# Rebalanced weight slices around the scan and attention, a relocated wait on the scan output, and layer-norm statistics taken inside the expert passes

A Trainium2 kernel in raw Bass, reviewed for correctness before it was run.

## The reference

~~~python
import math
import jax, jax.numpy as jnp
from jax import lax
import numpy as np
D_MODEL = 1024
BATCH = 1
SEQ = 256
DEPTH = 1
CHUNK = 64
SWA_HEADS = 16
SWA_KV_HEADS = 4
SWA_HEAD_DIM = 64
SWA_WINDOW = 128
SWA_WIN_CHUNKS = SWA_WINDOW // CHUNK
GDN_HEADS = 8
GDN_DK = 128
GDN_DV = 128
CONV_K = 4
N_GROUPS = 4
EXPERTS_PER_GROUP = 8
N_EXPERTS = N_GROUPS * EXPERTS_PER_GROUP
TOP_K = 2
D_EXPERT = 256
PLE_DIM = 256
LN_EPS = 1e-5
NORM_EPS = 1e-6
NEG_INF = -1e30
DN_ALPHA = (2 * DEPTH) ** 0.25
DN_BETA = (8 * DEPTH) ** -0.25
A_Q = SWA_HEADS * SWA_HEAD_DIM
A_KV = SWA_KV_HEADS * SWA_HEAD_DIM
B_QK = GDN_HEADS * GDN_DK
B_V = GDN_HEADS * GDN_DV
B_QKV = 2 * B_QK + B_V
SPLIT_SIZES = (A_Q, A_KV, A_KV, B_QKV, B_V, GDN_HEADS, GDN_HEADS, D_MODEL, D_MODEL)
IN_WIDTH = sum(SPLIT_SIZES)
kernel_name = 'hybrid_swa_sink_gdn_hmoe_deepnorm_block'
def layer_norm(x, g, b):
    xf = x.astype(jnp.float32)
    mu = jnp.mean(xf, axis=-1, keepdims=True)
    xc = xf - mu
    var = jnp.mean(xc * xc, axis=-1, keepdims=True)
    y = xc * lax.rsqrt(var + LN_EPS) * g.astype(jnp.float32) + b.astype(jnp.float32)
    return y.astype(x.dtype)
def l2norm(x):
    return x * lax.rsqrt(jnp.sum(x * x, axis=-1, keepdims=True) + NORM_EPS)
def swa_sink_attention(q, k, v, sink):
    B, T = q.shape[0], q.shape[1]
    n_c = T // CHUNK
    G = SWA_HEADS // SWA_KV_HEADS
    W = SWA_WIN_CHUNKS
    qc = q.reshape(B, n_c, CHUNK, SWA_KV_HEADS, G, SWA_HEAD_DIM)
    kc = k.reshape(B, n_c, CHUNK, SWA_KV_HEADS, SWA_HEAD_DIM)
    vc = v.reshape(B, n_c, CHUNK, SWA_KV_HEADS, SWA_HEAD_DIM)
    pad = ((0, 0), (W - 1, 0), (0, 0), (0, 0), (0, 0))
    kp = jnp.pad(kc, pad)
    vp = jnp.pad(vc, pad)
    kb = jnp.concatenate([kp[:, w:w + n_c] for w in range(W)], axis=2)
    vb = jnp.concatenate([vp[:, w:w + n_c] for w in range(W)], axis=2)
    slot_chunk = jnp.arange(W * CHUNK)[None, :] // CHUNK
    valid = (jnp.arange(n_c)[:, None] + slot_chunk - (W - 1)) >= 0
    s = jnp.einsum('bcqhgd,bckhd->bchgqk', qc, kb, preferred_element_type=jnp.float32)
    s = s * (SWA_HEAD_DIM ** -0.5)
    s = jnp.where(valid[None, :, None, None, None, :], s, NEG_INF)
    sk = sink.astype(jnp.float32).reshape(SWA_KV_HEADS, G)[None, None, :, :, None, None]
    m = jnp.maximum(jnp.max(s, axis=-1, keepdims=True), sk)
    pr = jnp.exp(s - m)
    den = jnp.sum(pr, axis=-1, keepdims=True) + jnp.exp(sk - m)
    pr = (pr / den).astype(v.dtype)
    o = jnp.einsum('bchgqk,bckhd->bcqhgd', pr, vb)
    return o.reshape(B, T, SWA_HEADS * SWA_HEAD_DIM)
def causal_short_conv(x, w):
    C = x.shape[-1]
    y = lax.conv_general_dilated(x, w[:, None, :].astype(x.dtype), window_strides=(1,),
                                 padding=[(CONV_K - 1, 0)],
                                 dimension_numbers=('NWC', 'WIO', 'NWC'),
                                 feature_group_count=C)
    return jax.nn.silu(y)
def gated_delta_rule(q, k, v, g, beta):
    B, T, H, dk = q.shape
    dv = v.shape[-1]
    n_c = T // CHUNK
    def chunks(a):
        return a.reshape(B, n_c, CHUNK, H, -1).transpose(0, 3, 1, 2, 4)
    q = chunks(q) * (dk ** -0.5)
    k = chunks(k)
    v = chunks(v)
    g = g.reshape(B, n_c, CHUNK, H).transpose(0, 3, 1, 2)
    beta = beta.reshape(B, n_c, CHUNK, H).transpose(0, 3, 1, 2)
    gc = jnp.cumsum(g, axis=-1)
    tril = jnp.tril(jnp.ones((CHUNK, CHUNK), dtype=bool))
    strict = jnp.tril(jnp.ones((CHUNK, CHUNK), dtype=bool), -1)
    diff = gc[..., :, None] - gc[..., None, :]
    decay = jnp.where(tril, jnp.exp(jnp.where(tril, diff, 0.0)), 0.0)
    k_beta = k * beta[..., None]
    L = jnp.where(strict, jnp.einsum('bhnid,bhnjd->bhnij', k_beta, k) * decay, 0.0)
    eye = jnp.eye(CHUNK, dtype=jnp.float32)
    t_inv = lax.linalg.triangular_solve(eye + L, jnp.broadcast_to(eye, L.shape),
                                        left_side=True, lower=True, unit_diagonal=True)
    u = jnp.einsum('bhnij,bhnjd->bhnid', t_inv, v * beta[..., None])
    w = jnp.einsum('bhnij,bhnjd->bhnid', t_inv, k_beta * jnp.exp(gc)[..., None])
    a_intra = jnp.where(tril, jnp.einsum('bhnid,bhnjd->bhnij', q, k) * decay, 0.0)
    q_dec = q * jnp.exp(gc)[..., None]
    k_dec = k * jnp.exp(gc[..., -1:] - gc)[..., None]
    g_last = jnp.exp(gc[..., -1])
    def step(S, inp):
        w_c, u_c, qd_c, kd_c, a_c, gl_c = inp
        v_new = u_c - w_c @ S
        o_c = qd_c @ S + a_c @ v_new
        S = S * gl_c[..., None, None] + jnp.swapaxes(kd_c, -1, -2) @ v_new
        return S, o_c
    mv = lambda a: jnp.moveaxis(a, 2, 0)
    xs = (mv(w), mv(u), mv(q_dec), mv(k_dec), mv(a_intra), jnp.moveaxis(g_last, 2, 0))
    S0 = jnp.zeros((B, H, dk, dv), jnp.float32)
    _, o = lax.scan(step, S0, xs)
    return o.transpose(1, 0, 3, 2, 4).reshape(B, T, H, dv)
def gated_deltanet(qkv, z, beta_logit, a_logit, conv_w, a_log, dt_bias, norm_g):
    B, T = qkv.shape[0], qkv.shape[1]
    out_dtype = qkv.dtype
    h = causal_short_conv(qkv, conv_w).astype(jnp.float32)
    q = l2norm(h[..., :B_QK].reshape(B, T, GDN_HEADS, GDN_DK))
    k = l2norm(h[..., B_QK:2 * B_QK].reshape(B, T, GDN_HEADS, GDN_DK))
    v = h[..., 2 * B_QK:].reshape(B, T, GDN_HEADS, GDN_DV)
    g = -jnp.exp(a_log.astype(jnp.float32)) * jax.nn.softplus(
        a_logit.astype(jnp.float32) + dt_bias.astype(jnp.float32))
    beta = jax.nn.sigmoid(beta_logit.astype(jnp.float32))
    o = gated_delta_rule(q, k, v, g, beta)
    o = o * lax.rsqrt(jnp.mean(o * o, axis=-1, keepdims=True) + NORM_EPS) * norm_g.astype(jnp.float32)
    o = o * jax.nn.silu(z.astype(jnp.float32)).reshape(B, T, GDN_HEADS, GDN_DV)
    return o.reshape(B, T, B_V).astype(out_dtype)
def hierarchical_moe(h, w_rg, b_rg, w_re, b_re, w_gate, w_up, w_down):
    B, T, D = h.shape
    hf = h.reshape(-1, D)
    n_tok = hf.shape[0]
    g_logit = (hf @ w_rg + b_rg).astype(jnp.float32)
    g_prob = jax.nn.softmax(g_logit, axis=-1)
    g_val, g_idx = lax.top_k(g_prob, 1)
    e_logit = (hf @ w_re + b_re).astype(jnp.float32).reshape(n_tok, N_GROUPS, EXPERTS_PER_GROUP)
    e_logit = jnp.take_along_axis(e_logit, g_idx[:, :, None], axis=1)[:, 0]
    e_prob = jax.nn.softmax(e_logit, axis=-1)
    top_w, top_i = lax.top_k(e_prob, TOP_K)
    top_w = top_w / jnp.sum(top_w, axis=-1, keepdims=True)
    expert_id = g_idx * EXPERTS_PER_GROUP + top_i
    weights = g_val * top_w
    combine = jnp.sum(jax.nn.one_hot(expert_id, N_EXPERTS, dtype=jnp.float32) * weights[..., None], axis=1)
    combine = combine.astype(hf.dtype)
    out = jnp.zeros_like(hf)
    for e in range(N_EXPERTS):
        he = jax.nn.silu(hf @ w_gate[e]) * (hf @ w_up[e])
        out = out + combine[:, e:e + 1] * (he @ w_down[e])
    return out.reshape(B, T, D)
def setup_inputs(seed: int = 0) -> dict:
    key = jax.random.key(seed)
    ks = jax.random.split(key, 32)
    L = DEPTH
    f32 = jnp.float32
    def nrm(k, shape, fan_in, scale=1.0):
        return jax.random.normal(k, shape, f32) * (scale * fan_in ** -0.5)
    def gain(k, shape):
        return 1.0 + 0.02 * jax.random.normal(k, shape, f32)
    def bias(k, shape):
        return 0.01 * jax.random.normal(k, shape, f32)
    x = jax.random.normal(ks[0], (BATCH, SEQ, D_MODEL), f32)
    p = jax.random.normal(ks[1], (DEPTH, BATCH, SEQ, PLE_DIM), f32)
    w_in = nrm(ks[2], (L, D_MODEL, IN_WIDTH), D_MODEL)
    attn_sink = 0.5 * jax.random.normal(ks[3], (L, SWA_HEADS), f32)
    conv_w = nrm(ks[4], (L, CONV_K, B_QKV), CONV_K)
    a_log = jnp.log(jax.random.uniform(ks[5], (L, GDN_HEADS), f32, minval=1.0, maxval=16.0))
    dt = jnp.exp(jax.random.uniform(ks[6], (L, GDN_HEADS), f32)
                 * (math.log(0.1) - math.log(0.001)) + math.log(0.001))
    dt_bias = dt + jnp.log(-jnp.expm1(-dt))
    gdn_norm_g = gain(ks[7], (L, GDN_DV))
    w_branch_a = nrm(ks[8], (L, A_Q, D_MODEL), A_Q, DN_BETA)
    w_branch_b = nrm(ks[9], (L, B_V, D_MODEL), B_V, DN_BETA)
    w_out = nrm(ks[10], (L, D_MODEL, D_MODEL), D_MODEL, DN_BETA)
    ln1_g = gain(ks[11], (L, D_MODEL))
    ln1_b = bias(ks[12], (L, D_MODEL))
    w_route_group = nrm(ks[13], (L, D_MODEL, N_GROUPS), D_MODEL)
    b_route_group = bias(ks[14], (L, N_GROUPS))
    w_route_expert = nrm(ks[15], (L, D_MODEL, N_EXPERTS), D_MODEL)
    b_route_expert = bias(ks[16], (L, N_EXPERTS))
    w_exp_gate = nrm(ks[17], (L, N_EXPERTS, D_MODEL, D_EXPERT), D_MODEL)
    w_exp_up = nrm(ks[18], (L, N_EXPERTS, D_MODEL, D_EXPERT), D_MODEL)
    w_exp_down = nrm(ks[19], (L, N_EXPERTS, D_EXPERT, D_MODEL), D_EXPERT, DN_BETA)
    w_ple_gate = nrm(ks[20], (L, D_MODEL, D_MODEL), D_MODEL)
    b_ple_gate = bias(ks[21], (L, D_MODEL))
    w_ple_proj = nrm(ks[22], (L, PLE_DIM, D_MODEL), PLE_DIM, DN_BETA)
    ln2_g = gain(ks[23], (L, D_MODEL))
    ln2_b = bias(ks[24], (L, D_MODEL))
    return {'x': x, 'p': p, 'w_in': w_in, 'attn_sink': attn_sink, 'conv_w': conv_w,
            'a_log': a_log, 'dt_bias': dt_bias, 'gdn_norm_g': gdn_norm_g,
            'w_branch_a': w_branch_a, 'w_branch_b': w_branch_b, 'w_out': w_out,
            'ln1_g': ln1_g, 'ln1_b': ln1_b,
            'w_route_group': w_route_group, 'b_route_group': b_route_group,
            'w_route_expert': w_route_expert, 'b_route_expert': b_route_expert,
            'w_exp_gate': w_exp_gate, 'w_exp_up': w_exp_up, 'w_exp_down': w_exp_down,
            'w_ple_gate': w_ple_gate, 'b_ple_gate': b_ple_gate, 'w_ple_proj': w_ple_proj,
            'ln2_g': ln2_g, 'ln2_b': ln2_b}
def reference(x, p, w_in, attn_sink, conv_w, a_log, dt_bias, gdn_norm_g,
              w_branch_a, w_branch_b, w_out, ln1_g, ln1_b,
              w_route_group, b_route_group, w_route_expert, b_route_expert,
              w_exp_gate, w_exp_up, w_exp_down,
              w_ple_gate, b_ple_gate, w_ple_proj, ln2_g, ln2_b):
    B, T, _ = x.shape
    split_points = np.cumsum(SPLIT_SIZES)[:-1].tolist()
    h = x
    for i in range(DEPTH):
        proj = h @ w_in[i]
        qa, ka, va, qkv_b, z_b, beta_logit, a_logit, gate_a, gate_b = jnp.split(proj, split_points, axis=-1)
        ya = swa_sink_attention(qa.reshape(B, T, SWA_HEADS, SWA_HEAD_DIM),
                                ka.reshape(B, T, SWA_KV_HEADS, SWA_HEAD_DIM),
                                va.reshape(B, T, SWA_KV_HEADS, SWA_HEAD_DIM),
                                attn_sink[i])
        yb = gated_deltanet(qkv_b, z_b, beta_logit, a_logit, conv_w[i], a_log[i], dt_bias[i], gdn_norm_g[i])
        merged = jax.nn.sigmoid(gate_a) * (ya @ w_branch_a[i]) + jax.nn.sigmoid(gate_b) * (yb @ w_branch_b[i])
        h = layer_norm(DN_ALPHA * h + merged @ w_out[i], ln1_g[i], ln1_b[i])
        ffn = hierarchical_moe(h, w_route_group[i], b_route_group[i], w_route_expert[i], b_route_expert[i],
                               w_exp_gate[i], w_exp_up[i], w_exp_down[i])
        ple = jax.nn.sigmoid(h @ w_ple_gate[i] + b_ple_gate[i]) * (p[i] @ w_ple_proj[i])
        h = layer_norm(DN_ALPHA * h + ffn + ple, ln2_g[i], ln2_b[i])
    return h
_drawn_inputs = setup_inputs
def setup_inputs(seed=0):
    import zlib
    import numpy as np
    out = dict(_drawn_inputs(seed))
    spreads = {}
    factors = {'attn_sink': 60.761,
     'gdn_norm_g': 32.944,
     'ln1_b': 4.647,
     'b_route_group': 22.204,
     'b_route_expert': 7.131,
     'b_ple_gate': 200.0,
     'ln2_g': 24.537,
     'ln2_b': 48.139,
     'w_branch_a': 2.79,
     'ln1_g': 2.67}
    for name, (base, spread) in spreads.items():
        noise = np.random.default_rng([zlib.crc32(name.encode()), seed]).standard_normal(out[name].shape)
        drawn = base * np.exp(spread * noise) if base else spread * noise
        out[name] = __import__('jax').numpy.asarray(drawn.astype(out[name].dtype))
    for name, factor in factors.items():
        out[name] = (out[name] * factor).astype(out[name].dtype)
    return out
~~~

## The kernel before

This version passed the check below.

Parts that the change does not touch are left out, as marked.

~~~python
import math
from contextlib import ExitStack
import concourse.bass as bass
from concourse import mybir
from concourse.alu_op_type import AluOpType as ALU
F32 = mybir.dt.float32
F32R = mybir.dt.float32r
I32 = mybir.dt.int32
U32 = mybir.dt.uint32
ACT = mybir.ActivationFunctionType
AX_X = mybir.AxisListType.X
P = 128
KB = 1024
D = 1024
T = 256
TT = T // P
KT = D // P
C = 64
NC = T // C
HALVES = (slice(0, 4), slice(4, 8))
ATT_SLICES = ((3, 2, 1), (5, 2, 2), (5, 2, 2), (5, 2, 3))
TURN_SLICES = 1
H = 8
HP = 8
KVH = 4
TAPS = 4
U = H * TT
N_EXP = 32
N_GRP = 4
EPG = N_EXP // N_GRP
F = 256
SLOTS = 64
PASSES = T // SLOTS
PLE = 256
ALPHA = 2.0 ** 0.25
LN_EPS = 1e-5
NORM_EPS = 1e-6
BIG = 1e30
W = 512
NARROW = {"ab": 1, "rt": 2}
QA, KA, VA, QB, KB_, VB, ZB, BETA, GA, GB = 0, 1024, 1280, 1536, 2560, 3584, 4608, 5632, 5648, 6672
LEAD = 5
RING = 8
CHUNK = 4
RAWS = 4
# ... lines 46 to 62 left out
def build(nc, x, p, w_in, attn_sink, conv_w, a_log, dt_bias, gdn_norm_g, w_branch_a, w_branch_b, w_out,
# ... lines 64 to 91 left out
    with ctx:
        BASE = 17 * KB
# ... lines 94 to 119 left out
        neg_a = perm("neg_a", [P, H])
        gc = perm("gc", [P, TT, H])
        to_end = perm("to_end", [P, TT, H])
        g_chunk = perm("g_chunk", [P, NC, H])
        smax = perm("smax", [P, 2, HP])
        sden = perm("sden", [P, 2, HP])
        sexp = perm("sexp", [P, 2, HP])
        o_sum = perm("o_sum", [P, TT, H])
        o_rs = perm("o_rs", [P, TT, H])
        stats = perm("stats", [P, TT, 2, 6])
        mv = perm("mv", [P, TT, 2])
        rstd = perm("rstd", [P, TT])
# ... lines 132 to 154 left out
        STREAM = (cursor[0] + 127) // 128 * 128
# ... lines 156 to 158 left out
        XT = STREAM + 64 * KB
# ... lines 160 to 180 left out
        S = area("S", [P, H, P], 40)
        R = area("R", [P, D], 44)
# ... lines 183 to 196 left out
        LT = area("LT", [P, U, C], 40)
# ... lines 198 to 219 left out
        w_dn = [at(f"w_dn{s}", [P, 2, D], F32, dn_off[s]) for s in range(4)]
        acc = at("acc", [P, TT, D], F32, XT)
        th_p = at("th_p", [P, TT, D], F32, XT + 8 * KB)
        hk_hi = area("hk_hi", [P, TT, D], 40, F32R)
# ... lines 224 to 234 left out
        psD = ctx.enter_context(nc.psum_tensor("psD", [P, 4, 512], F32))
        psX = ctx.enter_context(nc.psum_tensor("psX", [P, 4, 512], F32))
# ... lines 237 to 241 left out
        def sem(name):
            return ctx.enter_context(nc.semaphore(name))
        load_sem = [sem(f"raw_loaded{m}") for m in range(RAWS)]
        hi_ready, lo_ready, slice_used = sem("hi_ready"), sem("lo_ready"), sem("slice_used")
        block_done, block_read = sem("block_done"), sem("block_read")
        x_loaded = [sem(f"x_loaded{hf}") for hf in range(2)]
        small_loaded, bias_loaded = sem("small_loaded"), sem("bias_loaded")
        ident_ready, biases_ready, consts = sem("ident_ready"), sem("biases_ready"), sem("consts")
        tr_done, hi_made, lo_made = sem("transposed"), sem("pair_hi_made"), sem("pair_lo_made")
        vec, act_s, pool_s = sem("vector_chain"), sem("scalar_chain"), sem("pool_chain")
        def wait(eng, s, v):
            if not isinstance(v, int) or v > 0:
                eng.wait_ge(s, v)
# ... lines 255 to 283 left out
        gram, gram_read, eg_used = sem("grams"), sem("grams_read"), sem("eg_applied")
        vtr, vb_ready, ktr, kdec_ready = sem("v_turned"), sem("vb_ready"), sem("k_turned"), sem("kdec_ready")
        lev_masked, lev_prod, lev_copied, lev_join, inv_ready = (
            sem("level_masked"), sem("level_product"), sem("level_copied"), sem("level_joined"), sem("inverse_level"))
        ks_done, r_ready, vn_done, vn_ready, o_done, o_read, ds_done, s_scaled, s_ready = (
            sem("ks_done"), sem("r_ready"), sem("vn_done"), sem("vn_ready"), sem("o_done"), sem("o_read"),
            sem("ds_done"), sem("s_scaled"), sem("s_ready"))
        o_squared, o_summed, o_rs_ready, o_final = sem("o_squared"), sem("o_summed"), sem("o_rs"), sem("o_final")
        o_gated, o_squared_act = sem("o_gated"), sem("o_squared_act")
        sc_done, sc_shift, sc_exp, sc_den, pr_ready, pt_done, pt_read, pv_done, ya_hi, ya_made = (
            sem("scores_done"), sem("scores_shifted"), sem("scores_exp"), sem("scores_den"), sem("probs_ready"),
            sem("probs_turned"), sem("probs_turned_read"), sem("pv_done"), sem("ya_hi"), sem("ya_made"))
        z_th, z_norm, ax_ready, x2_loaded, ln1_loaded = (sem("z_tanh"), sem("z_norm"), sem("ax_ready"),
                                                         sem("x_again_loaded"), sem("ln1_loaded"))
        gb_ready, merged_ready = sem("gated_a_ready"), sem("merged_ready")
        ln_var, ln_rstd, ln_centred, h_ready = sem("ln_var"), sem("ln_rstd"), sem("ln_centred"), sem("h_ready")
        p_loaded, p_turned, p_hi, p_made = sem("p_loaded"), sem("p_turned"), sem("p_hi"), sem("p_made")
        pleb_loaded, ln2_loaded, pg_in, pg_th = sem("pleb_loaded"), sem("ln2_loaded"), sem("ple_in"), sem("ple_tanh")
        ple_added, hk_hi_ready, hk_ready = sem("ple_added"), sem("hk_hi_ready"), sem("hk_ready")
        rt_in, rt_exp, rt_picked, rt_cum, rt_done = (sem("route_logits"), sem("route_exp"), sem("route_picked"),
                                                     sem("route_cum"), sem("route_done"))
        gu_load = [sem(f"w_gu_loaded{s_}") for s_ in range(4)]
        dn_load = [sem(f"w_dn_loaded{s_}") for s_ in range(4)]
        quad_ready = sem("quad_selection_ready")
        sel_ready, gather_done, gath_ready, gu_done, gus_ready, t_done, silu_done, he_ready = (
            sem("sel_ready"), sem("gather_done"), sem("gathered_ready"), sem("gate_up_done"), sem("gate_up_read"),
            sem("turned_done"), sem("silu_done"), sem("hidden_ready"))
        dn_done, yhi_ready, ylo_ready, selt_done, selt_ready, sc_out, acc_added = (
            sem("down_done"), sem("y_hi_ready"), sem("y_lo_ready"), sem("sel_turned"), sem("sel_turned_read"),
            sem("scattered"), sem("acc_added"))
        stored, sink_ready, z_free, pass_shift = sem("stored"), sem("sink_ready"), sem("norm_gain_halved"), sem("pass_shift")
        o_sq = area("o_sq", [P, TT, D], 40)
        load_counts, totals = [], [0] * RAWS
        for m, (b_, _, _) in enumerate(loads):
            totals[raw_place[m]] += 32 if names[b_] == "rt" else 16
            load_counts.append(totals[raw_place[m]])
        def load_count(m):
            return load_counts[m]
        def dtb_rows():
            return dtb[:].unsqueeze(1).to_broadcast([P, TT, H])
        def neg_rows():
            return neg_a[:].unsqueeze(1).to_broadcast([P, TT, H])
        def win_slices(b, k0, n):
            name, _, _, off, wd = blocks[b]
            src = {"wa": w_branch_a, "wb": w_branch_b, "wo": w_out, "pg": w_ple_gate, "pp": w_ple_proj}.get(name, w_in)
            return src[0].rearrange("(k p) n -> p k n", p=P)[:, k0:k0 + n, off:off + wd]
        def raw_slice(j):
# ... lines 331 to 345 left out
        def _(sp):
            for hf in range(2):
                cs = slice(hf * W, (hf + 1) * W)
                sp.dma_start(x_tok[:, :, cs], x[0].rearrange("(t p) d -> p t d", p=P)[:, :, cs]
                             ).then_inc(x_loaded[hf], 16)
            def load(m):
                b, k0, n = loads[m]
# ... lines 353 to 371 left out
            for m, (b, k0, n) in enumerate(loads):
# ... lines 373 to 375 left out
                if b == last["wb"]:
                    sp.wait_ge(ds_done, NC - 1)
                    sp.dma_start(x_again[:], x[0].rearrange("(t q) d -> q t d", q=P)).then_inc(x2_loaded, 16)
                if b == last["wa"]:
                    sp.wait_ge(ya_made, NC)
                    sp.dma_start(ln1g[:], ln1_g[0:1].to_broadcast([P, D])).then_inc(ln1_loaded, 16)
                    sp.dma_start(ln1b[:], ln1_b[0:1].to_broadcast([P, D])).then_inc(ln1_loaded, 16)
# ... lines 383 to 418 left out
            with sp.If(again > 0):
                with sp.Fori(1, PASSES) as r:
                    with sp.Fori(0, N_EXP // 4) as i:
                        quad_loads(r, i)
# ... lines 423 to 427 left out
        def _(pe):
            mm, tr = nc.tensor.matmul, nc.tensor.transpose
            at_slice = [0]
            def slices_pe(n):
                for _ in range(n):
# ... lines 433 to 437 left out
                    if kt == 0:
                        if b >= 2:
                            pe.wait_ge(block_read, b - 1)
                        if act_pair == "ya":
                            pe.wait_ge(ya_made, NC)
                        elif act_pair == "p":
                            pe.wait_ge(p_made, 1)
# ... lines 445 to 494 left out
            pe.wait_ge(ident_ready, 1)
            for hf in range(2):
                pe.wait_ge(x_loaded[hf], 16)
                turn_tokens(x_tok, range(2 * hf, 2 * hf + 2))
            slices_pe(4)
            pe.wait_ge(small_loaded, 16 * 5)
# ... lines 501 to 591 left out
            def scan_a(n):
# ... lines 593 to 598 left out
                else:
                    pe.wait_ge(s_ready, n)
                    pe.wait_ge(o_read, n)
                    for h in range(H):
                        ins = mm(xbank[rows, h * P:(h + 1) * P], kbT[:, h, tok], S[:, h, :], start=True, stop=True)
# ... lines 604 to 610 left out
                rows = slice(b * C, (b + 1) * C)
                if n > 0:
                    pe.wait_ge(r_ready, n)
                for h in range(H):
                    rhs = vb[rows, t, h * P:(h + 1) * P] if n == 0 else R[rows, h * P:(h + 1) * P]
                    ins = mm(xbank[rows, h * P:(h + 1) * P], invT[rows, h * TT + t, :], rhs, start=True, stop=True)
                ins.then_inc(vn_done, 1)
            def scan_c(n):
                t, b = n // 2, n % 2
                rows = slice(b * C, (b + 1) * C)
                pe.wait_ge(vn_ready, n + 1)
                if n < NC - 1:
                    for h in range(H):
                        ins = mm(xbank[:, h * P:(h + 1) * P], kdec[rows, t, h * P:(h + 1) * P],
                                 v_new[rows, h * P:(h + 1) * P], start=True, stop=True)
                    ins.then_inc(ds_done, 1)
                for h in range(H):
                    ins = mm(xbank[rows, 1024 + h * P:1024 + (h + 1) * P], attT[rows, h * TT + t, :],
                             v_new[rows, h * P:(h + 1) * P], start=(n == 0 and h % 4 == 0), stop=True,
                             skip_group_check=True)
                ins.then_inc(o_done, 1)
            for n in range(NC):
                scan_a(n)
                slices_pe(1)
                scan_b(n)
                slices_pe(1)
                scan_c(n)
                slices_pe(1)
            def att_scores(c):
                if c == 0:
                    pe.wait_ge(block_read, kv_b + 1)
                    pe.wait_ge(o_read, NC)
                elif c == 1:
                    pe.wait_ge(lo_made, 8)
                else:
                    pe.wait_ge(ya_made, c)
                for hp in range(HP):
                    g = hp // 2
                    for hh in range(2):
                        rows = slice(hh * C, (hh + 1) * C)
                        q_ = qaT[rows, hp, c * C:(c + 1) * C]
                        o = xbank[rows, hp * P:(hp + 1) * P]
                        if c == 0:
                            ins = mm(o[:, 0:C], q_, kaT[rows, g, 0:C], start=True, stop=True)
                        elif c % 2:
                            ins = mm(o, q_, kaT[rows, g, (c - 1) * C:(c + 1) * C], start=True, stop=True)
                        else:
                            mm(o[:, 0:C], q_, kaT[rows, g, c * C:(c + 1) * C], start=True, stop=True)
                            ins = mm(o[:, C:P], q_, kaT[rows, g, (c - 1) * C:c * C], start=True, stop=True)
                ins.then_inc(sc_done, 1)
            def att_turn(c):
                kk = C if c == 0 else P
                for hp in range(HP):
                    if hp % (HP // 2) == 0:
                        pe.wait_ge(pr_ready, 2 * c + 2 * hp // HP + 1)
                    ins = tr(xbank[0:kk, 1024 + hp * P:1024 + (hp + 1) * P], pr[:, hp, 0:kk], ident[:])
                ins.then_inc(pt_done, 1)
            def att_pv(c):
                kk = C if c == 0 else P
                vt = (0, 0, 2, 1)[c]
                pe.wait_ge(pt_read, c + 1)
                for g in range(KVH):
                    for hh in range(2):
                        rows = slice(hh * C, (hh + 1) * C)
                        ins = mm(xbank[rows, 2 * g * C:(2 * g + 2) * C], va[0:kk, vt, g * C:(g + 1) * C],
                                 prT[0:kk, 2 * g:2 * g + 2, hh * C:(hh + 1) * C], start=True, stop=True)
                ins.then_inc(pv_done, 1)
            for c in range(NC):
                att_scores(c)
                slices_pe(ATT_SLICES[c][0])
                att_turn(c)
                slices_pe(ATT_SLICES[c][1])
                att_pv(c)
                slices_pe(ATT_SLICES[c][2])
                if c == 0:
                    slices_pe(TURN_SLICES)
# ... lines 687 to 690 left out
            slices_pe(wa_mid - at_slice[0])
            pe.wait_ge(ya_made, NC)
            pe.wait_ge(p_loaded, 16)
            for k in range(2):
# ... lines 695 to 722 left out
            def gather(step, part, a):
                wait(pe, gath_ready, step - 1)
                for k in range(4 * part + 2 * a, 4 * part + 2 * a + 2):
                    for t in range(TT):
# ... lines 727 to 732 left out
            def turn_sel(g, e):
# ... lines 734 to 739 left out
                ins.then_inc(selt_done, 1)
            def scatter(m, par, hf):
                pe.wait_ge(ylo_ready, 2 * m + hf + 1)
                for t in range(TT):
                    if hf:
                        pe.wait_ge(acc_added, 4 * m + 2 + t)
                    for part in (y_hi, y_lo):
                        ins = mm(psX[:, t, :], selT[:, par, t, :], part[:, hf * W:(hf + 1) * W],
                                 start=part is y_hi, stop=part is y_lo)
                    ins.then_inc(sc_out, 1)
            def expert_pair(r, i, q, first=False):
# ... lines 751 to 770 left out
                for a in range(2):
                    pe.wait_ge(gus_ready, 2 * n + a + 1)
                    if a == 0:
                        pe.wait_ge(acc_added, 4 * n + 1)
                    for f in range(4):
                        ins = mm(psX[:, a, f * C:(f + 1) * C], gus[:, a, f * P:(f + 1) * P], stack_eye[:],
# ... lines 777 to 780 left out
                pe.wait_ge(he_ready, 2 * n + 2)
                for hf in range(2):
                    for k in range(2):
                        for a in range(2):
                            if hf == 0 and k == 0:
                                pe.wait_ge(dn_load[2 * par + a], 128 * r + 32 * i + 16 * half + 16)
                            ins = mm(psX[a * C:(a + 1) * C, 2 + hf, :], he[:, a, k, :],
                                     w_dn[2 * par + a][:, k, hf * W:(hf + 1) * W], start=k == 0, stop=k == 1,
                                     skip_group_check=True)
                    ins.then_inc(dn_done, 1)
            def expert_pass(r):
# ... lines 792 to 802 left out
                with pe.Fori(1, N_EXP // 8) as i:
                    for q in range(4):
                        expert_pair(r, i, q)
                for hf in range(2):
                    scatter(16 * r + 15, 1, hf)
            expert_pass(0)
            again = pe.value_load(more[0:1, 0:1])
            with pe.If(again > 0):
                with pe.Fori(1, PASSES) as r:
                    expert_pass(r)
        @block.scalar
        def _(act):
# ... lines 815 to 825 left out
            def evacuate(b):
# ... lines 827 to 855 left out
                elif name == "pp":
                    fn(acc[:, :, n * W:(n + 1) * W], tok, ACT.Copy, scale=0.5).then_inc(block_read, 1)
                elif name in ("ga", "gb"):
                    if name == "ga" and n == 0:
# ... lines 860 to 901 left out
            act.wait_ge(small_loaded, 16 * 5)
            by_half = sink_all[:].rearrange("p (q two) -> p two q", two=2)
            for hh in range(2):
                ins = fn(sink[hh * C:(hh + 1) * C, :], by_half[hh * C:(hh + 1) * C, hh, :], ACT.Copy)
# ... lines 906 to 932 left out
            norm_rs(2)
            slices_act(8)
            norm_rs(3)
            slices_act(4)
            slices_act(4)
            act.wait_ge(grow, 1)
            act.wait_ge(z_free, 1)
            fn(eg[:], xbank[:].rearrange("p (h t) -> p h t", h=H), ACT.Exp).then_inc(eg_ready, 1)
            slices_act(4)
            act.wait_ge(dec_masked, 2)
            fn(dec_sub[:], dec_sub[:], ACT.Exp)
            fn(dec_up[:], dec_up[:], ACT.Exp).then_inc(dec_ready, 1)
            slices_act(2)
            slices_act(2)
            slices_act(2)
            slices_act(2)
            for lev in range(1, 6):
                act.wait_ge(lev_prod, lev)
                fn(prod[:], xbank[:, 0:1024].rearrange("p (u c) -> p u c", u=U), ACT.Copy).then_inc(lev_copied, 1)
                slices_act(4)
            for n in range(NC):
                t, b = n // 2, n % 2
                rows = slice(b * C, (b + 1) * C)
                slices_act(1)
                act.wait_ge(vn_done, n + 1)
                fn(v_new[rows, :], xbank[rows, 0:1024], ACT.Copy).then_inc(vn_ready, 1)
                slices_act(1)
                act.wait_ge(o_done, n + 1)
                fn(o_tok[rows, t, :], xbank[rows, 1024:2048], ACT.Copy).then_inc(o_read, 1)
                if n == NC - 1:
                    act.wait_ge(o_read, NC)
                    fn(o_sq[:, 1, :], o_tok[:, 1, :], ACT.Square).then_inc(o_squared_act, 1)
                slices_act(1)
            for c in range(NC):
                kk = C if c == 0 else P
                for i_, hv in enumerate(HALVES):
                    act.wait_ge(sc_shift, 2 * c + i_ + 1)
                    if i_ == 0:
                        fn(sexp[:, 0, :], sexp[:, 0, :], ACT.Exp)
                    fn(pr[:, hv, 0:kk], pr[:, hv, 0:kk], ACT.Exp).then_inc(sc_exp, 1)
                slices_act(ATT_SLICES[c][0])
                act.wait_ge(pt_done, c + 1)
                fn(prT[0:kk], xbank[0:kk, 1024:2048].rearrange("p (c t) -> p c t", c=HP), ACT.Copy).then_inc(pt_read, 1)
                if c == 0:
                    act.wait_ge(o_summed, 1)
                    link(fn(o_rs[:], o_sum[:], ACT.Ln, scale=1.0 / P, bias=eps_norm[:, 0:1]))
                    settle()
                    fn(o_rs[:], o_rs[:], ACT.Exp, scale=-0.5).then_inc(o_rs_ready, 1)
                slices_act(ATT_SLICES[c][1])
                act.wait_ge(pv_done, c + 1)
                fn(pairs["ya"][0][:, :, c * C:(c + 1) * C], xbank[:, 0:512].rearrange("p (c t) -> p c t", c=HP),
                   ACT.Copy).then_inc(ya_hi, 1)
                slices_act(ATT_SLICES[c][2])
                if c == 0:
                    slices_act(TURN_SLICES)
                    pair_hi("yb", 1)
# ... lines 989 to 1027 left out
            def expert_pass(r):
# ... lines 1029 to 1032 left out
                with act.Fori(0, N_EXP // 8) as i:
                    for q in range(4):
# ... lines 1035 to 1044 left out
                        take_sel(g + 1, 1 - par)
                        for hf in range(2):
                            act.wait_ge(dn_done, 2 * n + hf + 1)
                            fn(y_hi[:, hf * W:(hf + 1) * W], psX[:, 2 + hf, :], ACT.Copy,
                               scale=w_slot[:, par:par + 1]).then_inc(yhi_ready, 1)
            expert_pass(0)
            act.wait_ge(rt_done, 1)
            again = act.value_load(more[0:1, 0:1])
            with act.If(again > 0):
                with act.Fori(1, PASSES) as r:
                    expert_pass(r)
            norm_rstd(1)
        @block.vector
        def _(dve):
# ... lines 1059 to 1061 left out
            def evacuate(b):
# ... lines 1063 to 1115 left out
                elif name == "wo":
                    dve.wait_ge(block_done, b + 1)
                    dve.wait_ge(ax_ready, 1)
                    for t in range(TT):
                        link(v.scalar_tensor_tensor(h_tok[:, t, c0:c0 + W], tok[:, t, :], 0.5, x_again[:, t, c0:c0 + W],
                                                    ALU.mult, ALU.add))
                        settle()
                        link(v.bn_stats(stats[:, t, n, :], h_tok[:, t, c0:c0 + W]))
                    v.engine_nop().then_inc(block_read, 1)
                elif name == "rt":
# ... lines 1126 to 1138 left out
            def finish(b):
# ... lines 1140 to 1146 left out
                elif name == "pg":
                    dve.wait_ge(pg_th, n + 1)
                    cs = slice(n * W, (n + 1) * W)
                    link(v.scalar_tensor_tensor(acc[:, :, cs], th_p[:, :, cs], 1.0, acc[:, :, cs], ALU.add, ALU.mult))
                    settle()
                    v.scalar_tensor_tensor(acc[:, :, cs], h_tok[:, :, cs], ALPHA, acc[:, :, cs], ALU.mult, ALU.add
                                           ).then_inc(ple_added, 1)
                    if n:
                        dve.wait_ge(ple_added, 2)
                        v.engine_nop().then_inc(acc_added, 1)
            def slices_dve(n):
                for _ in range(n):
# ... lines 1159 to 1187 left out
            settle()
            v.scalar_tensor_tensor(decay_g[:], soft[:], -1.0, neg_rows(), ALU.mult, ALU.mult).then_inc(ab3, 1)
            link(v.reciprocal(beta[:], beta[:]))
            settle()
            v.tensor_scalar(beta_half[:], beta[:], 0.5, None, ALU.mult).then_inc(beta_ready, 1)
            slices_dve(4)
            dve.wait_ge(cum_done, 1)
            link(v.tensor_copy(gc[:], xbank[:, 0:16].rearrange("p (t h) -> p t h", t=TT)))
            link(v.tensor_copy(g_chunk[:], xbank[:, 32:64].rearrange("p (n h) -> p n h", n=NC)))
            settle()
            v.tensor_tensor(to_end[:], xbank[:, 16:32].rearrange("p (t h) -> p t h", t=TT), gc[:], ALU.subtract
                            ).then_inc(cum_read, 1)
            slices_dve(4)
            slices_dve(8)
            slices_dve(8)
            slices_dve(8)
            slices_dve(4)
            dve.wait_ge(brow, 1)
            dve.wait_ge(normed, 4)
            v.tensor_tensor(kbT[:], kT[:], xbank[:].rearrange("p (h t) -> p h t", h=H), ALU.mult).then_inc(kb_ready, 1)
            slices_dve(4)
            dve.wait_ge(grow, 1)
            dve.wait_ge(eg_ready, 1)
            rows_u = xbank[:].rearrange("p (u two c) -> p two u c", two=2, c=C)
            gcu = gc[:].rearrange("p t h -> p h t")
            for b in range(2):
                rows = slice(b * C, (b + 1) * C)
                gview = gc[rows].rearrange("p t h -> p h t").unsqueeze(3).to_broadcast([C, H, TT, C])
                dview = dec_sub[rows].rearrange("p (h t) c -> p h t c", t=TT)
                rview = xbank[rows, :].rearrange("p (h t two c) -> p two h t c", t=TT, two=2, c=C)[:, b]
                ins = v.tensor_tensor(dview, gview, rview, ALU.subtract)
            ins.then_inc(dec_raw, 1)
            slices_dve(4)
            dve.wait_ge(gram, 1)
            dve.wait_ge(dec_ready, 1)
            uv = lambda b0: xbank[:, b0 * 512:b0 * 512 + 1024].rearrange("p (u c) -> p u c", u=U)
            eye_u = stack_eye[:].unsqueeze(1).to_broadcast([P, U, C])
            v.tensor_tensor(LT[:], uv(0), dec_up[:], ALU.mult).then_inc(gram_read, 1)
            dve.wait_ge(gram, 2)
            v.tensor_tensor(inv[:], uv(2), dec_sub[:], ALU.mult).then_inc(gram_read, 1)
            dve.wait_ge(gram_read, 2)
            v.tensor_tensor(inv[:], eye_u, inv[:], ALU.subtract).then_inc(inv_ready, 1)
            link(v.tensor_tensor(invT[:], LT[:], level_mask[:, 0:1, :].to_broadcast([P, U, C]), ALU.mult))
            settle()
            v.tensor_tensor(invT[:], eye_u, invT[:], ALU.subtract).then_inc(inv_ready, 1)
            slices_dve(2)
            dve.wait_ge(gram, 3)
            v.tensor_tensor(attT[:], uv(0), dec_up[:], ALU.mult).then_inc(gram_read, 1)
# ... lines 1236 to 1240 left out
                                beta_half[:, t, :].unsqueeze(2).to_broadcast([P, H, P]), ALU.mult).then_inc(vb_ready, 1)
            slices_dve(2)
            dve.wait_ge(cum_exp, 1)
            for t in range(TT):
                dve.wait_ge(ktr, t + 1)
                v.tensor_tensor(kdec[:, t, :].rearrange("p (h c) -> p h c", h=H),
                                xbank[:, t * D:(t + 1) * D].rearrange("p (h c) -> p h c", h=H),
                                to_end[:, t, :].unsqueeze(2).to_broadcast([P, H, P]), ALU.mult).then_inc(kdec_ready, 1)
            slices_dve(2)
            for lev in range(1, 6):
                slices_dve(2)
                if lev < 5:
                    dve.wait_ge(lev_join, 2 * lev - 1)
                    v.tensor_tensor(inv[:], inv[:], uv(2), ALU.subtract).then_inc(inv_ready, 1)
                dve.wait_ge(lev_join, min(2 * lev, 9))
                v.tensor_tensor(invT[:], invT[:], uv(0), ALU.subtract).then_inc(inv_ready, 1)
                slices_dve(2)
            for n in range(NC):
                t, b = n // 2, n % 2
                rows = slice(b * C, (b + 1) * C)
                if n > 0:
                    dve.wait_ge(ks_done, 2 * n - 1)
                    v.tensor_tensor(R[rows, :], vb[rows, t, :], xbank[rows, 0:1024], ALU.subtract).then_inc(r_ready, 1)
                slices_dve(2)
                if n < NC - 1:
                    dve.wait_ge(ds_done, n + 1)
                    src = xbank[:, 0:1024].rearrange("p (h c) -> p h c", h=H)
                    if n == 0:
                        v.tensor_copy(S[:], src).then_inc(s_ready, 1)
                    else:
                        dve.wait_ge(s_scaled, n)
                        v.tensor_tensor(S[:], S[:], src, ALU.add).then_inc(s_ready, 1)
                slices_dve(1)
            for c in range(NC):
                kk = C if c == 0 else P
                scv = xbank[:, 0:1024].rearrange("p (c t) -> p c t", c=HP)[:, :, 0:kk]
                dve.wait_ge(sink_ready, 1)
                dve.wait_ge(sc_done, c + 1)
                if c:
                    dve.wait_ge(pt_done, c)
                    dve.wait_ge(sc_den, c)
                link(v.tensor_reduce(smax[:, 0, :], scv, AX_X, ALU.max))
                settle()
                link(v.tensor_tensor(smax[:, 1, :], smax[:, 0, :], sink[:], ALU.max))
                settle()
                link(v.tensor_tensor(sexp[:, 0, :], sink[:], smax[:, 1, :], ALU.subtract))
                settle()
                for hv in HALVES:
                    v.tensor_tensor(pr[:, hv, 0:kk], scv[:, hv], smax[:, 1, hv].unsqueeze(2).to_broadcast([P, HP // 2, kk]),
                                    ALU.subtract).then_inc(sc_shift, 1)
                slices_dve(1)
                for i_, hv in enumerate(HALVES):
                    dve.wait_ge(sc_exp, 2 * c + i_ + 1)
                    link(v.tensor_reduce(sden[:, 0, hv], pr[:, hv, 0:kk], AX_X, ALU.add))
                settle()
                link(v.tensor_tensor(sden[:, 1, :], sden[:, 0, :], sexp[:, 0, :], ALU.add))
# ... lines 1297 to 1303 left out
                if c == 0:
                    dve.wait_ge(o_squared, 1)
                    dve.wait_ge(o_squared_act, 1)
                    v.tensor_reduce(o_sum[:], o_sq[:].rearrange("p t (h c) -> p t h c", h=H), AX_X, ALU.add
                                    ).then_inc(o_summed, 1)
                slices_dve(ATT_SLICES[c][0] + ATT_SLICES[c][1] - 1)
                dve.wait_ge(ya_hi, c + 1)
                hi, lo = pairs["ya"]
                v.tensor_tensor(lo[:, :, c * C:(c + 1) * C], xbank[:, 0:512].rearrange("p (c t) -> p c t", c=HP),
                                hi[:, :, c * C:(c + 1) * C].bitcast(F32), ALU.subtract).then_inc(ya_made, 1)
                if c == 0:
                    dve.wait_ge(o_rs_ready, 1)
                    for t in range(TT):
                        dve.wait_ge(o_gated, t + 1)
                        ov = o_tok[:, t, :].rearrange("p (h c) -> p h c", h=H)
                        v.tensor_tensor(ov, ov, o_rs[:, t, :].unsqueeze(2).to_broadcast([P, H, P]), ALU.mult
                                        ).then_inc(o_final, 1)
                slices_dve(ATT_SLICES[c][2])
                if c == 0:
                    slices_dve(TURN_SLICES)
# ... lines 1324 to 1334 left out
            def layer_norm(n, src, g_, b_, ready):
                settle()
                for t in range(TT):
                    v.bn_aggr(mv[:, t, :], stats[:, t].rearrange("p q s -> p (q s)")).then_inc(ln_var, 1)
                for t in range(TT):
                    dve.wait_ge(ln_var, TT * n + t + 1)
# ... lines 1341 to 1429 left out
            def expert_pass(r):
# ... lines 1431 to 1439 left out
                if isinstance(r, int):
                    slices_dve(1)
                    finish(len(blocks) - 1)
                def add_outputs(m, hf):
                    cs = slice(hf * W, (hf + 1) * W)
                    for t in range(TT):
                        dve.wait_ge(sc_out, 4 * m + 2 * hf + t + 1)
                        dve.wait_ge(acc_added, 4 * m + 1)
                        v.tensor_tensor(acc[:, t, cs], acc[:, t, cs], psX[:, t, :], ALU.add).then_inc(acc_added, 1)
                def expert_pair(i, q, first=False):
                    par, half = q % 2, q // 2
# ... lines 1451 to 1454 left out
                        select_quad(bass.ds(8 * i + 2 * q + 4, 4))
                    dve.wait_ge(selt_done, g + 1)
                    select(g + 1, bass.ds(8 * i + 2 * q + 2, 2))
                    for a in range(2):
                        dve.wait_ge(gu_done, 2 * n + a + 1)
                        v.tensor_copy(gus[:, a, :], psD[:, 2 + a, :]).then_inc(gus_ready, 1)
                        if not first:
                            add_outputs(n - 1, a)
                    for a in range(2):
                        dve.wait_ge(silu_done, 2 * n + a + 1)
                        v.tensor_tensor(he[:, a], psX[:, a, 2 * C:4 * C].rearrange("p (k s) -> p k s", k=2),
                                        sg[:, a], ALU.mult).then_inc(he_ready, 1)
                    for hf in range(2):
                        dve.wait_ge(yhi_ready, 2 * n + hf + 1)
                        cs = slice(hf * W, (hf + 1) * W)
                        v.scalar_tensor_tensor(y_lo[:, cs], psX[:, 2 + hf, :], w_slot[:, par:par + 1],
                                               y_hi[:, cs].bitcast(F32), ALU.mult, ALU.subtract
                                               ).then_inc(ylo_ready, 1)
                for q in range(4):
                    expert_pair(0, q, first=q == 0)
                with dve.Fori(1, N_EXP // 8) as i:
                    for q in range(4):
                        expert_pair(i, q)
                for hf in range(2):
                    add_outputs(16 * r + 15, hf)
            dve.wait_ge(rt_done, 1)
            expert_pass(0)
            again = dve.value_load(more[0:1, 0:1])
            with dve.If(again > 0):
                with dve.Fori(1, PASSES) as r:
                    expert_pass(r)
                dve.wait_ge(acc_added, 64 * PASSES + 1)
            dve.wait_ge(acc_added, 65)
            for t in range(TT):
                for q in range(2):
                    link(v.bn_stats(stats[:, t, q, :], acc[:, t, q * W:(q + 1) * W]))
            dve.wait_ge(ln2_loaded, 32)
            layer_norm(1, acc, ln2g, ln2b, h_ready)
        @block.gpsimd
        def _(pool):
            g_ = nc.gpsimd
            count_up, settle = chain(pool, pool_s)
            def link(ins):
                count_up(ins)
                settle()
            def keep(t_, pattern, base, cm, fill=0.0, op=ALU.is_ge):
                link(g_.affine_select(out=t_, in_=t_, pattern=pattern, compare_op=op, fill=fill, base=base,
                                      channel_multiplier=cm))
            link(g_.memset(ident[:], 0.0))
            keep(ident[:], [[-1, P]], 0, 1, 1.0, ALU.not_equal)
            pool.nop().then_inc(ident_ready, 1)
            link(g_.memset(conv_in[:, :, :, 0:TAPS - 1], 0.0))
            link(g_.memset(eps_l2[:, 0:1], 4 * NORM_EPS))
            link(g_.memset(eps_l2[:, 1:2], 4 * NORM_EPS * P))
            link(g_.memset(eps_ln[:], LN_EPS))
            link(g_.memset(eps_norm[:], NORM_EPS))
            link(g_.memset(one[:], 1.0))
            pool.nop().then_inc(biases_ready, 1)
            for m in (ones, half_rows):
# ... lines 1514 to 1537 left out
            for b in range(2):
                rows = slice(b * C, (b + 1) * C)
                keep(mask_upper[rows, :], [[1, C]], 0, -1, -BIG)
                keep(mask_sub[rows, :].rearrange("p (a two) -> p two a", two=2)[:, 0], [[-2, C // 2]], -1, 1, 0.0,
                     ALU.not_equal)
                for lev in range(6):
                    s_ = 1 << lev
                    m = level_mask[rows, lev, :].rearrange("p (a two s) -> p a two s", two=2, s=s_)
                    link(g_.memset(m[:, :, 0, :], 0.0))
                    for lo_, base, cm in ((True, 0, 1), (False, s_ - 1, -1)):
# ... lines 1548 to 1573 left out
            for lev in range(1, 6):
                if lev > 2:
                    pool.wait_ge(lev_prod, lev - 2)
                g_.tensor_tensor(LT_lev[:, lev % 2], LT[:], d4(level_mask[:, lev, :]), ALU.mult).then_inc(lev_masked, 1)
            for n in range(1, NC - 1):
                pool.wait_ge(ks_done, 2 * n)
                g_.tensor_tensor(S[:], S[:], g_chunk[:, n, :].unsqueeze(2).to_broadcast([P, H, P]), ALU.mult
                                 ).then_inc(s_scaled, 1)
            for n in range(2):
# ... lines 1583 to 1587 left out
                ins.then_inc(z_norm, 1)
            pool.wait_ge(ks_done, 2 * (NC - 1))
            g_.tensor_tensor(o_sq[:, 0, :], o_tok[:, 0, :], o_tok[:, 0, :], ALU.mult).then_inc(o_squared, 1)
            pool.wait_ge(z_norm, 2)
# ... lines 1592 to 1597 left out
_INS = ["x", "p", "w_in", "attn_sink", "conv_w", "a_log", "dt_bias", "gdn_norm_g", "w_branch_a", "w_branch_b",
        "w_out", "ln1_g", "ln1_b", "w_route_group", "b_route_group", "w_route_expert", "b_route_expert",
        "w_exp_gate", "w_exp_up", "w_exp_down", "w_ple_gate", "b_ple_gate", "w_ple_proj", "ln2_g", "ln2_b"]
_OUTS = [((1, 256, 1024), "float32")]
def kernel(**inputs):
# ... lines 1603 to 1608 left out
    for name in _INS:
        a = _np.ascontiguousarray(inputs[name])
        arrays[f"in_{name}_dram"] = a
        args.append(nc.dram_tensor(f"in_{name}_dram", a.shape, _mybir.dt.from_np(a.dtype), kind="ExternalInput").ap())
    for i, (shape, dtype) in enumerate(_OUTS):
        dt = _mybir.dt.from_np(_np.dtype(dtype))
        args.append(nc.dram_tensor(f"out_{i}_dram", shape, dt, kind="ExternalOutput").ap())
# ... lines 1616 to 1619 left out
~~~

## The change

The aim is to shorten two serial stretches. After the last scan step the tensor engine goes straight into the first attention scores: one weight slice moves ahead of `scan_c(3)`, and the wait for the scan output's evacuation moves from the scores to the first probability transpose, which is what reuses those banks. At the kernel's end, `bn_stats` for the second layer norm runs per half right after each half's last accumulation, counted by the new semaphore `stats_made`. Two unused views are dropped.

~~~diff
--- before.py
+++ after.py
@@ -17,9 +17,10 @@
 KT = D // P
 C = 64
 NC = T // C
 HALVES = (slice(0, 4), slice(4, 8))
-ATT_SLICES = ((3, 2, 1), (5, 2, 2), (5, 2, 2), (5, 2, 3))
+SCAN_SLICES = ((1, 1, 1), (1, 1, 1), (1, 1, 1), (1, 2, 0))
+ATT_SLICES = ((4, 2, 1), (5, 2, 2), (5, 2, 2), (5, 2, 2))
 TURN_SLICES = 1
 H = 8
 HP = 8
 KVH = 4
@@ -303,8 +304,9 @@
         rt_in, rt_exp, rt_picked, rt_cum, rt_done = (sem("route_logits"), sem("route_exp"), sem("route_picked"),
                                                      sem("route_cum"), sem("route_done"))
         gu_load = [sem(f"w_gu_loaded{s_}") for s_ in range(4)]
         dn_load = [sem(f"w_dn_loaded{s_}") for s_ in range(4)]
+        stats_made = sem("stats_made")
         quad_ready = sem("quad_selection_ready")
         sel_ready, gather_done, gath_ready, gu_done, gus_ready, t_done, silu_done, he_ready = (
             sem("sel_ready"), sem("gather_done"), sem("gathered_ready"), sem("gate_up_done"), sem("gate_up_read"),
             sem("turned_done"), sem("silu_done"), sem("hidden_ready"))
@@ -630,17 +632,16 @@
                              skip_group_check=True)
                 ins.then_inc(o_done, 1)
             for n in range(NC):
                 scan_a(n)
-                slices_pe(1)
+                slices_pe(SCAN_SLICES[n][0])
                 scan_b(n)
-                slices_pe(1)
+                slices_pe(SCAN_SLICES[n][1])
                 scan_c(n)
-                slices_pe(1)
+                slices_pe(SCAN_SLICES[n][2])
             def att_scores(c):
                 if c == 0:
                     pe.wait_ge(block_read, kv_b + 1)
-                    pe.wait_ge(o_read, NC)
                 elif c == 1:
                     pe.wait_ge(lo_made, 8)
                 else:
                     pe.wait_ge(ya_made, c)
@@ -659,8 +660,10 @@
                             ins = mm(o[:, C:P], q_, kaT[rows, g, (c - 1) * C:c * C], start=True, stop=True)
                 ins.then_inc(sc_done, 1)
             def att_turn(c):
                 kk = C if c == 0 else P
+                if c == 0:
+                    pe.wait_ge(o_read, NC)
                 for hp in range(HP):
                     if hp % (HP // 2) == 0:
                         pe.wait_ge(pr_ready, 2 * c + 2 * hp // HP + 1)
                     ins = tr(xbank[0:kk, 1024 + hp * P:1024 + (hp + 1) * P], pr[:, hp, 0:kk], ident[:])
@@ -952,18 +955,18 @@
                 slices_act(4)
             for n in range(NC):
                 t, b = n // 2, n % 2
                 rows = slice(b * C, (b + 1) * C)
-                slices_act(1)
+                slices_act(SCAN_SLICES[n][0])
                 act.wait_ge(vn_done, n + 1)
                 fn(v_new[rows, :], xbank[rows, 0:1024], ACT.Copy).then_inc(vn_ready, 1)
-                slices_act(1)
+                slices_act(SCAN_SLICES[n][1])
                 act.wait_ge(o_done, n + 1)
                 fn(o_tok[rows, t, :], xbank[rows, 1024:2048], ACT.Copy).then_inc(o_read, 1)
                 if n == NC - 1:
                     act.wait_ge(o_read, NC)
                     fn(o_sq[:, 1, :], o_tok[:, 1, :], ACT.Square).then_inc(o_squared_act, 1)
-                slices_act(1)
+                slices_act(SCAN_SLICES[n][2])
             for c in range(NC):
                 kk = C if c == 0 else P
                 for i_, hv in enumerate(HALVES):
                     act.wait_ge(sc_shift, 2 * c + i_ + 1)
@@ -1207,10 +1210,8 @@
             v.tensor_tensor(kbT[:], kT[:], xbank[:].rearrange("p (h t) -> p h t", h=H), ALU.mult).then_inc(kb_ready, 1)
             slices_dve(4)
             dve.wait_ge(grow, 1)
             dve.wait_ge(eg_ready, 1)
-            rows_u = xbank[:].rearrange("p (u two c) -> p two u c", two=2, c=C)
-            gcu = gc[:].rearrange("p t h -> p h t")
             for b in range(2):
                 rows = slice(b * C, (b + 1) * C)
                 gview = gc[rows].rearrange("p t h -> p h t").unsqueeze(3).to_broadcast([C, H, TT, C])
                 dview = dec_sub[rows].rearrange("p (h t) c -> p h t c", t=TT)
@@ -1260,18 +1261,18 @@
                 rows = slice(b * C, (b + 1) * C)
                 if n > 0:
                     dve.wait_ge(ks_done, 2 * n - 1)
                     v.tensor_tensor(R[rows, :], vb[rows, t, :], xbank[rows, 0:1024], ALU.subtract).then_inc(r_ready, 1)
-                slices_dve(2)
+                slices_dve(SCAN_SLICES[n][0] + SCAN_SLICES[n][1])
                 if n < NC - 1:
                     dve.wait_ge(ds_done, n + 1)
                     src = xbank[:, 0:1024].rearrange("p (h c) -> p h c", h=H)
                     if n == 0:
                         v.tensor_copy(S[:], src).then_inc(s_ready, 1)
                     else:
                         dve.wait_ge(s_scaled, n)
                         v.tensor_tensor(S[:], S[:], src, ALU.add).then_inc(s_ready, 1)
-                slices_dve(1)
+                slices_dve(SCAN_SLICES[n][2])
             for c in range(NC):
                 kk = C if c == 0 else P
                 scv = xbank[:, 0:1024].rearrange("p (c t) -> p c t", c=HP)[:, :, 0:kk]
                 dve.wait_ge(sink_ready, 1)
@@ -1474,21 +1475,24 @@
                     expert_pair(0, q, first=q == 0)
                 with dve.Fori(1, N_EXP // 8) as i:
                     for q in range(4):
                         expert_pair(i, q)
+                wait(dve, stats_made, 4 * r)
                 for hf in range(2):
                     add_outputs(16 * r + 15, hf)
+                    dve.wait_ge(acc_added, 64 * r + 63 + 2 * hf)
+                    for t in range(TT):
+                        v.bn_stats(stats[:, t, hf, :], acc[:, t, hf * W:(hf + 1) * W]).then_inc(stats_made, 1)
             dve.wait_ge(rt_done, 1)
             expert_pass(0)
             again = dve.value_load(more[0:1, 0:1])
             with dve.If(again > 0):
                 with dve.Fori(1, PASSES) as r:
                     expert_pass(r)
                 dve.wait_ge(acc_added, 64 * PASSES + 1)
+                dve.wait_ge(stats_made, 4 * PASSES)
             dve.wait_ge(acc_added, 65)
-            for t in range(TT):
-                for q in range(2):
-                    link(v.bn_stats(stats[:, t, q, :], acc[:, t, q * W:(q + 1) * W]))
+            dve.wait_ge(stats_made, 4)
             dve.wait_ge(ln2_loaded, 32)
             layer_norm(1, acc, ln2g, ln2b, h_ready)
         @block.gpsimd
         def _(pool):
~~~

## The check

The check is the build for the chip, then a run in the instruction-level simulator with its race detector on. The run must end, and the outputs must be finite and agree with the reference within bounds. The ways it can end:

A. it passes
B. a data race: two accesses to the same memory (SBUF, PSUM or DRAM) that nothing orders, a PSUM bank conflict among them
C. a semaphore race: a wait that different increments can meet, or an increment or clear that is not ordered with a wait and can change what the wait sees
D. deadlock or hang: instructions wait on each other for ever, whether the build finds the cycle, the simulator stops, or the run times out
E. NaN or inf turns up in an output or on the way
F. wrong values: finite, but they differ from the reference by more than the check allows
G. a read of memory that was never written or still holds another tile's data, or an access out of bounds
H. the build refuses the kernel: no space, an operand or instruction that the hardware rules do not allow, or a check of the builder such as low-precision accumulation
I. the chip stops the program with an error

## The review, before the run

**Moved `o_read` wait (most exposed to a PSUM race).** `att_scores(0)` writes `xbank[rows, hp*P:...]`, columns 0:1024, which is banks 0 and 1. The scalar engine may still be copying `xbank[rows, 1024:2048]`, banks 2 and 3, into `o_tok`. The banks are disjoint, and `start=True` clears written-bits only in its own bank (Trainium skill, PSUM page).

Earlier readers of banks 0-1 are all ordered before the scores:
- The `v_new` copy is covered by `pe.wait_ge(vn_ready, n + 1)` in `scan_c(3)`.
- The subtraction into `R` is covered by `r_ready` 3 in `scan_b(3)`.
- The last state update is covered by `s_ready` 3 in `scan_a(3)`.

`att_turn(0)` is the first writer of columns 1024:2048, and it now holds `pe.wait_ge(o_read, NC)`.

**Indirect uses of the old wait.** `sc_done` no longer implies that `o_tok` is written. The vector engine then writes `smax`, `sexp` and `pr`. PE completes in order, so the scan's reads of `v_new` and `attT` are over when `sc_done` rises. `pr` cannot share with `o_tok` or `o_sq`, since both are live later in c=0. The reduction over `o_sq` has its own waits, `o_squared` and `o_squared_act`. `o_sq[:, 1, :]` overlays `R`, and the scalar engine still waits `o_read` NC before writing it.

**Slice totals.** Scan: 12 before, 3+3+3+3 = 12 after. Attention: 6+9+9+10 = 34 before, 7+9+9+9 = 34 after. PE, ACT and DVE all take their counts from the same tables. In n=3 DVE runs 1+2 then 0, ACT 1, 2, 0, and PE 1, 2, 0.

**Deadlock.** From c=0's turn to c=3's `att_pv`, PE is one slice further along than before. In c=0, PE runs four slices after the scores. With `LEAD = 5` and `RING = 8`, ACT and DVE appear to prepare slices well ahead, so this gap should not starve PE. `pr_ready` does not depend on PE passing the turn.

A `ya` block starting before `att_pv(3)` would hang on `ya_made`. The `wb` blocks appear to precede `wa`, and `att_pv(3)` comes before the last `wb` slice. One extra slice does not reach `wa`. The `yb` pair is enforced by `lo_made` 8 at c=1.

**Evacuations.** One slice moves ahead of the last `o_tok` copy, so a block ending exactly there would be evacuated earlier. Its destination would have to overlay `attT` or `v_new` to matter. By rough count the `z` block ends before that point. The hidden block order makes this the least certain place.

**Statistics counts.** `acc_added` starts at 1 and gains 64 per pass. After `add_outputs(16*r+15, 0)` it is 1+64r+60+2 = 64r+63; after the second half it is 64r+65. Both match `64 * r + 63 + 2 * hf`, so `bn_stats` reads finished sums.

`stats_made` gains four per pass. `wait(dve, stats_made, 4 * r)` orders the rewrite in a later pass and is skipped at r=0. The final waits, 4 and `4 * PASSES`, are exact. The first layer norm's reads of `stats` end under its `ln_var` waits.

A later pass adds into `acc` after the previous pass's `bn_stats` read it. Both run on the vector engine, and `dve.wait_ge(pass_shift, r)` comes between them, on an increment behind that `bn_stats`. About 16 tokens per expert against 64 slots makes a second pass unlikely.

**Other points.** Dropping four `link` calls only lowers the local chain count, and `stats_made` replaces that ordering before `bn_aggr`. `bn_stats` keeps its 512-wide shape and its `[t, half]` slots, so numerics are unchanged. `rows_u` and `gcu` have no visible user.

Least trust: the shifted slice and evacuation positions around `scan_c(3)` and `att_pv(3)`.

A 81%, B 8%, C 2%, D 5%, E 0.5%, F 1.5%, G 1%, H 0.7%, I 0.3%
Forecast: A.

## The result

The version passed the check.

## Which parts matter

Each of these was run through the same check:

- the change without its part at lines 634 to 642 (from `slices_pe(1)`) of the kernel before: passed the check
- the change without its part at lines 1478 to 1490 (from `for hf in range(2):`) of the kernel before: passed the check

## Why

The version passed whole, and it also passed with either of two parts left out: the PE part from line 634, and the statistics part from line 1478. Neither part is needed for a right result. Both move work earlier, and the question is what orders the new positions.

**Scores beside the scan output's copy.** `att_scores(0)` writes columns 0:1024 of `xbank`. The scalar engine's last scan copy, `fn(o_tok[rows, t, :], xbank[rows, 1024:2048], ACT.Copy)`, reads columns 1024:2048. At 512 fp32 per bank these are banks 0-1 against banks 2-3.

The skill's PSUM page sets the collision rule by bank and quadrant, and `start=True` clears written-bits only in its own bank, so the overlap is legal. Earlier readers of banks 0-1 are finished. `scan_a(3)` waits `s_ready` 3, `scan_b(3)` waits `r_ready` 3, and `scan_c(3)` waits `vn_ready` 4.

**The first write into banks 2-3.** `att_turn(0)` holds `pe.wait_ge(o_read, NC)`. A second chain points the same way. The scalar engine itself executes `act.wait_ge(o_read, NC)` before the exponentials that raise `sc_exp`. The vector engine waits for those before summing, and PE waits for `pr_ready`. The line that raises `pr_ready` is left out, so this second chain is read rather than proved. Scores that reached past column 1024 would have broken the early start, since they would land in banks still being read (not run).

**Slice positions.** Scan totals stay at 12. Attention totals stay at 34: 6+9+9+10 before, 7+9+9+9 after. PE runs one slice earlier before `scan_c(3)`, and again from c=0's turn to c=3's `att_pv`.

With the PE part left out, PE kept 1, 1, 1 at n=3 while the scalar and vector engines used 1, 2, 0, and that version passed. So the engines tolerate a one-slice difference in position there. Unequal totals would be a different slip. PE's later `slices_pe(wa_mid - at_slice[0])` appears to run up to a fixed slice whatever the tables say, and the slice code is left out, so what unequal totals would do cannot be read here (not run).

**Statistics.** `acc_added` is 1 before pass 0's first addition. Each pass has 16 pairs of four additions, 64 in all. After the last pair's first half the count is 1+64r+60+2 = 64r+63, and after its second half 64r+65. `dve.wait_ge(acc_added, 64 * r + 63 + 2 * hf)` asks for exactly these values.

That both instructions run on the vector engine does not replace the wait. The skill's VectorE page says program order there does not make a read after write safe. A constant two lower would have let `bn_stats` start beside the additions it must follow (not run).

The four `bn_stats` are no longer linked into the local chain, so the `settle()` at the head of `layer_norm` no longer covers them. `dve.wait_ge(stats_made, 4)` takes its place, and 4 is the first pass's full count. With a second pass, `dve.wait_ge(stats_made, 4 * PASSES)` asks for 16. `wait(dve, stats_made, 4 * r)` orders the rewriting of `stats` between passes.

**Not settled.** No run shows whether the check's inputs entered the later passes, so the counts for r above 0 rest on reading. The slice code, the block order and several buffer placements are left out. That no other reader relied on the old, earlier `o_read` wait rests on the pass and its race detector. No timing is shown.

## On a chip

A simulator pass leaves open whether the real overlap of PE writes in banks 0-1 with ScalarE reads in banks 2-3 runs clean on a chip; the skill's PSUM page, which measured pairs on different banks without error, supports it. Nothing shown gives a chip run or says whether either move saves time.

## The review in hindsight

The review was right. The step that decided it was splitting `xbank` by bank, scores in columns 0:1024 and the pending copy in 1024:2048. It then found a wait covering each earlier reader of the first two banks. The exact count of `acc_added`, 64r+63 and 64r+65, closed the statistics part.

It named the shifted slice positions around `scan_c(3)` and `att_pv(3)` as the place of least trust. The run without the PE part shows slack at the first of these: PE one slice behind its new position at n=3 also passed. That run kept the new positions in the attention. The review could not read the ring code, so its caution was fair.

One small omission: it named no guard of banks 2-3 besides the new `pe.wait_ge(o_read, NC)` in `att_turn`. The scalar engine's own `act.wait_ge(o_read, NC)`, ahead of the exponentials, appears to order the same accesses through `sc_exp` and `pr_ready`. Following that chain might have justified a chance for B below 8%.

## What to carry to other kernels

When a wait moves later past a matmul, list the PSUM banks that matmul writes and find a wait for every earlier reader of those banks; a copy still running in other banks does not collide with it in PSUM. Check as well which SBUF accesses the old wait ordered. When a reduction moves up behind the last accumulation on the same VectorE, check that it waits on a semaphore at the exact count after that accumulation, because program order alone does not protect a read after write. When instructions leave a local wait chain, check that a new semaphore covers them before their reader.
